# A change to a kernel

A Trainium2 kernel in Tile. Each change is traced through the code before it is run; then its result is given, and at the end why.

## The inputs

From the reference program:

~~~python
D_MODEL = 1024
BATCH = 1
SEQ = 1024
DEPTH = 2
DEC_BATCH = 8
DEC_SEQ = 4
PAST_LEN = 1024
PAGE_SIZE = 128
N_BRANCH = 4
BRANCH_W = D_MODEL // 2
POOL_WINDOWS = (2, 4, 8, 16)
POOL_GROUPS = len(POOL_WINDOWS)
POOL_GC = BRANCH_W // POOL_GROUPS
POOL_BUF = max(POOL_WINDOWS) - 1
SCONV_K = 3
CCONV_K = 31
HEAD_DK = 64
HEAD_DV = 2 * HEAD_DK
N_HEADS = BRANCH_W // HEAD_DV
ATTN_SCALE = HEAD_DK ** -0.5
ROPE_THETA = 10000.0
Q_BLOCK = 128
EPS = 1e-6
IN_SIZES = (BRANCH_W, 3 * BRANCH_W, 2 * BRANCH_W, N_HEADS * 2 * HEAD_DK, N_HEADS * 2 * HEAD_DK, N_HEADS * HEAD_DV, N_BRANCH * BRANCH_W, N_BRANCH * D_MODEL)
N_IN = sum(IN_SIZES)
kernel_name = 'hybrid_pool_conv_diffattn_step'
_drawn_inputs = setup_inputs
def setup_inputs(seed: int = 0) -> dict:
    key = jax.random.key(seed)
    ks = iter(jax.random.split(key, 32))
    def nrm(shape, sc):
        return jax.random.normal(next(ks), shape, jnp.float32) * sc
    n_pages = PAST_LEN // PAGE_SIZE
    n_used = DEC_BATCH * n_pages
    n_pool = n_used + n_used // 4
    page_table = jax.random.permutation(next(ks), n_pool)[:n_used].reshape(DEC_BATCH, n_pages).astype(jnp.int32)
    return {
        'x_prompt': nrm((BATCH, SEQ, D_MODEL), 1.0),
        'x_sample': nrm((DEC_BATCH, DEC_SEQ, D_MODEL), 1.0),
        'cache_k': nrm((DEPTH, n_pool, PAGE_SIZE, N_HEADS, 2, HEAD_DK), 1.0),
        'cache_v': nrm((DEPTH, n_pool, PAGE_SIZE, N_HEADS, HEAD_DV), 1.0),
        'page_table': page_table,
        'state_pool': nrm((DEPTH, DEC_BATCH, POOL_BUF, BRANCH_W), 1.0),
        'state_sconv': nrm((DEPTH, DEC_BATCH, SCONV_K - 1, BRANCH_W), 1.0),
        'state_cconv': nrm((DEPTH, DEC_BATCH, CCONV_K - 1, BRANCH_W), 0.5),
        'c_prompt': nrm((BATCH, D_MODEL), 1.0),
        'c_sample': nrm((DEC_BATCH, D_MODEL), 1.0),
        'w_ada': nrm((DEPTH, D_MODEL, 3 * D_MODEL), 0.5 * D_MODEL ** -0.5),
        'b_ada': nrm((DEPTH, 3 * D_MODEL), 0.01),
        'g_pre': 1.0 + nrm((DEPTH, D_MODEL), 0.05),
        'g_post': 1.0 + nrm((DEPTH, D_MODEL), 0.05),
        'w_in': nrm((DEPTH, D_MODEL, N_IN), D_MODEL ** -0.5),
        'w_pool': nrm((DEPTH, POOL_GROUPS, POOL_GC, POOL_GC), POOL_GC ** -0.5),
        'pool_scale': 1.0 + nrm((DEPTH, BRANCH_W), 0.1),
        'w_sconv': nrm((DEPTH, SCONV_K, BRANCH_W), SCONV_K ** -0.5),
        'w_cconv': nrm((DEPTH, CCONV_K, BRANCH_W), CCONV_K ** -0.5),
        'b_cconv': nrm((DEPTH, BRANCH_W), 0.01),
        'g_cnorm': 1.0 + nrm((DEPTH, BRANCH_W), 0.05),
        'b_cnorm': nrm((DEPTH, BRANCH_W), 0.01),
        'lambda_qk': nrm((DEPTH, 4, HEAD_DK), 0.1),
        'g_subln': 1.0 + nrm((DEPTH, HEAD_DV), 0.05),
        'w_branch': nrm((DEPTH, N_BRANCH, BRANCH_W, D_MODEL), BRANCH_W ** -0.5),
        'w_o': nrm((DEPTH, D_MODEL, D_MODEL), D_MODEL ** -0.5),
    }
def setup_inputs(seed=0):
    import zlib
    import numpy as np
    out = dict(_drawn_inputs(seed))
    spreads = {}
    factors = {'g_post': 2.696,
     'b_cconv': 8.0,
     'g_cnorm': 6.752,
     'b_cnorm': 59.437,
     'lambda_qk': 7.467,
     'g_subln': 6.191,
     'pool_scale': 4.757}
    for name, (base, spread) in spreads.items():
        noise = np.random.default_rng([zlib.crc32(name.encode()), seed]).standard_normal(out[name].shape)
        drawn = base * np.exp(spread * noise) if base else spread * noise
        out[name] = __import__('jax').numpy.asarray(drawn.astype(out[name].dtype))
    for name, factor in factors.items():
        out[name] = (out[name] * factor).astype(out[name].dtype)
    return out
~~~

## The kernel

This version passes the check below. Parts that the changes do not touch are left out, as marked.

~~~python
import math
from collections import deque
from contextlib import ExitStack
import concourse.bass as bass
import concourse.tile as tile
from concourse import mybir
from concourse._compat import with_exitstack
F32 = mybir.dt.float32
F32R = mybir.dt.float32r
BF16 = mybir.dt.bfloat16
I32 = mybir.dt.int32
AF = mybir.ActivationFunctionType
# ... lines 13 to 15 left out
D = 1024
SEQ = 1024
DEPTH = 2
NB = 8
NT = 4
NS = NB * NT
T = SEQ + NS
TB = T // 3
NPR = SEQ - 2 * TB
KC = D // P
HD = 64
NH = 4
PAST = 1024
PAGE = 128
NPG = PAST // PAGE
# ... lines 31 to 35 left out
O_A, O_B, O_C, O_HB = 0, 512, 1024, 1536
O_VAL, O_GL = 2048, 2560
O_Q, O_K, O_V = 3072, 3584, 4096
O_MG, O_MRG = 4608, 6656
BR_A, BR_B, BR_C, BR_D = 0, 1, 2, 3
MERGE_ORDER = (BR_A, BR_B, BR_D, BR_C)
def layer_units():
    at = lambda o, i: ("in", o + i * P)
    kvq = lambda h: [at(O_K, h), at(O_V, h), at(O_Q, h)]
    mgd = lambda h: at(O_MG + BR_D * 512, h)
    mgb = lambda c: at(O_MG + BR_B * 512, c)
    c_, h_, b_ = (lambda c, o=o: at(o, c) for o in (O_C, O_HB, O_B))
    gl = lambda c: [at(O_GL, c), at(O_VAL, c)]
# ... lines 49 to 62 left out
VEC = {}
# ... lines 64 to 69 left out
CST = {}
# ... lines 71 to 76 left out
def step_kernel(ctx, tc, xT, wst, wada, kc, vc, ptab, stp, sts, stc, cT, vecs, wpool, lamqk, cst, rope,
                y_o, k_o, v_o, pp_o, sp_o, cp_o, ps_o, ss_o, cs_o):
    nc = tc.nc
    ve, sc, gp, te, sp = nc.vector, nc.scalar, nc.gpsimd, nc.tensor, nc.sync
# ... lines 81 to 88 left out
    LEFT, RIGHT = "left", "right"
# ... lines 90 to 108 left out
    hv = const("hv", DEPTH, 14)
# ... lines 110 to 127 left out
    def cv(name, l, i=0, n=1):
        o, _ = VEC[name]
# ... lines 130 to 134 left out
    class Ring:
        def __init__(self, pool, nst, nhl):
            self.pool, self.nst, self.nhl = pool, nst, nhl
            self.q, self.fin, self.st, self.hl = [], [], {}, {}
            self.nd = self.ns = 0
        def add(self, src):
            self.q.append(src)
            self.fin.append(False)
            return len(self.q) - 1
        def pump(self, upto, eng=None):
            while True:
                while self.nd < min(len(self.q), self.ns + self.nst):
                    t = self.pool("wst", 1024, bufs=self.nst)
                    sp.dma_start(out=t, in_=self.q[self.nd])
                    self.st[self.nd] = t
                    self.nd += 1
                i = self.ns
                if i >= self.nd or i > upto or (i >= self.nhl and not self.fin[i - self.nhl]):
                    return
                st = self.st.pop(i)
                hi, lo = self.pool("whi", 1024, bufs=self.nhl), self.pool("wlo", 1024, bufs=self.nhl)
                sc.activation(out=R(hi), in_=st, func=AF.Copy)
                (eng or ve).tensor_tensor(out=R(lo), in0=st, in1=hi, op=ALU.subtract)
                self.hl[i] = (hi, lo)
                self.ns += 1
        def get(self, i, k=KC):
            assert i in self.hl, (i, self.ns, self.nd)
            return self.hl[i]
        def done(self, i, eng=None, ahead=2):
            self.fin[i] = True
            del self.hl[i]
# ... lines 166 to 175 stand in the diff
            pr.append((wh[:, k], xh[:, k, c0:c0 + n]))
            pr.append((wh[:, k], xl[:, k, c0:c0 + n]))
            pr.append((wl[:, k], xh[:, k, c0:c0 + n]))
        return pr
    side, fill, later, nxt = deque(), deque(), deque(), deque()
    def step_side(n=1):
        for _ in range(n):
            while side:
                try:
                    next(side[0])
# ... lines 186 to 191 stand in the diff
    def step_fill(n):
        for _ in range(n):
            if fill:
                fill.popleft()[1]()
    def drain_fill(tag=None):
        while fill and (tag is None or any(t == tag for t, _ in fill)):
            fill.popleft()[1]()
    def after_item():
        while later:
            later.popleft()()
        while nxt:
            later.append(nxt.popleft())
# ... lines 204 to 207 left out
        sc.activation(out=ct2, in_=ct, func=AF.Tanh, scale=0.5)
        ve.scalar_tensor_tensor(out=ct2, in0=ct2, scalar=1.0, in1=ct, op0=ALU.add, op1=ALU.mult)
        ve.tensor_scalar(out=ct2, in0=ct2, scalar1=0.5, scalar2=None, op0=ALU.mult)
        ve.tensor_copy(out=R(scs[:, :, 0:9]), in_=ct2)
        ve.tensor_tensor(out=R(scs[:, :, 9:18]), in0=ct2, in1=scs[:, :, 0:9], op=ALU.subtract)
    def ada_unit(ring, idx, kq, acc):
        hi, lo = ring.get(idx)
        for k2 in range(2):
            k = kq * 2 + k2
            for w in (hi, lo):
                te.matmul(out=acc[:18, :], lhsT=R(scs[:, k]), rhs=R(w[:, k2 * 512:(k2 + 1) * 512]),
                          start=k == 0 and w is hi, stop=k == 7 and w is lo)
        ring.done(idx, ahead=3)
    def ada_close(l, n, acc, m18):
        pb = ms(72).rearrange("p (a b) -> p a b", b=18)
        for j in range(4):
            sc.activation(out=m18, in_=acc[:18, j * P:(j + 1) * P], func=AF.Copy)
            te.transpose(out=pb[:, j], in_=m18, identity=ident[:18, :18])
        m = modT[l][:, 4 * n:4 * n + 4]
        sc.activation(out=adat, in_=pb[:, :, 9:18], func=AF.Copy)
        ve.tensor_tensor(out=m, in0=pb[:, :, 0:9], in1=adat, op=ALU.add)
        ve.tensor_tensor(out=m, in0=m, in1=cv("b_ada", l, 4 * n, 4).unsqueeze(2).to_broadcast([P, 4, 9]), op=ALU.add)
    def make_A(l):
        g = cv("g_pre", l, 0, 8).unsqueeze(2).to_broadcast([P, 8, 9])
        ve.scalar_tensor_tensor(out=Am, in0=modT[l][:, 8:16], scalar=1.0, in1=g, op0=ALU.add, op1=ALU.mult)
    def make_G(l):
        g = cv("g_post", l, 0, 8).unsqueeze(2).to_broadcast([P, 8, 9])
        ve.tensor_tensor(out=GG, in0=modT[l][:, 16:24], in1=g, op=ALU.mult)
# ... lines 236 to 242 left out
        pb = ms(n)
        te.matmul(out=pb, lhsT=ones, rhs=ssq, start=True, stop=True)
        sc.activation(out=out, in_=pb, func=AF.Sqrt, bias=epsc, scale=scale)
        ve.reciprocal(out=out, in_=out)
# ... lines 247 to 255 left out
    def norm_apply(l, b, x, t, rs, hh, hl):
        cl = slice(b * TB, (b + 1) * TB)
        n = npr(b)
        ve.tensor_tensor(out=t, in0=x, in1=rs.unsqueeze(1).to_broadcast([P, KC, TB]), op=ALU.mult)
# ... lines 260 to 262 left out
        for k in range(KC):
            ve.tensor_scalar(out=t[:, k, :n], in0=t[:, k, :n], scalar1=Am[:, k, 0:1], scalar2=modT[l][:, k, 0:1],
                             op0=ALU.mult, op1=ALU.add)
            if k % 4 == 3:
                s = slice(k - 3, k + 1)
                sc.activation(out=R(hh[:, s, cl]), in_=t[:, s], func=AF.Copy)
                ve.tensor_tensor(out=R(hl[:, s, cl]), in0=t[:, s], in1=hh[:, s, cl], op=ALU.subtract)
    def setup():
        sp.dma_start(out=vec, in_=vecs)
        sp.dma_start(out=pt, in_=ptab)
        gp.memset(ones, 1.0)
        gp.memset(epsc, EPS)
        ve.tensor_copy(out=identb, in_=ident)
        ve.tensor_copy(out=maskb, in_=cc("mask"))
        ve.tensor_copy(out=maskdb, in_=cc("maskdec", 64))
        ve.tensor_copy(out=R(shr), in_=cc("shift"))
    def setup_lambda(l, lq):
        lam_init = 0.8 - 0.6 * math.exp(-0.3 * l)
        sp.dma_start(out=lq, in_=lamqk[l].unsqueeze(0).to_broadcast([P, 4, HD]))
        ve.tensor_tensor(out=lq[:, 0:2], in0=lq[:, 0::2], in1=lq[:, 1::2], op=ALU.mult)
        ve.tensor_reduce(out=lamt[:, 0:2], in_=lq[:, 0:2], axis=AX.X, op=ALU.add)
        sc.activation(out=lamt[:, 2:4], in_=lamt[:, 0:2], func=AF.Exp)
        ve.tensor_tensor(out=lamt[:, 0:1], in0=lamt[:, 3:4], in1=lamt[:, 2:3], op=ALU.subtract)
        ve.tensor_scalar(out=nlam[l], in0=lamt[:, 0:1], scalar1=-lam_init, scalar2=None, op0=ALU.add)
# ... lines 287 to 289 left out
        for o, name, f, w in ((0, "pool_scale", 0.5, 4), (4, "g_cnorm", 0.5, 4), (8, "b_cnorm", 0.5, 4),
                              (12, "g_subln", 0.5 * (1.0 - lam_init), 1)):
            ve.tensor_scalar(out=hv[:, l, o:o + w], in0=cv(name, l, 0, w), scalar1=f, scalar2=None, op0=ALU.mult)
    ada_q, ada_tail = deque(), deque()
    def layer(l, pos, h, near, far):
        hh, hl, hpool = h
# ... lines 296 to 298 left out
        def drive(units, sides=1, fills=(0,), order=None):
            items = order or [(u, b) for u in range(len(units)) for b in range(3)]
            left = {u: 3 for u in range(len(units))}
            for n, (u, b) in enumerate(items):
                key, ev = units[u]
# ... lines 304 to 310 stand in the diff
                if left[u] == 0:
# ... lines 312 to 318 stand in the diff
        knew, qsv = ep("knew", NH, NS), ep("qsv", NH, NS)
        vnew, gds = ep("vnew", NH, P, rows=NS), ep("gds", NH, NS)
        wn, fin, sqd, qf, rsd = ep("wn", P), ep("fin", 64), ep("sqd", 64), ep("qf", 64), ep("rsd", 64)
        sqs = ep("sqs", 256)
        qp_ = Pool(f"qp{l}", near, reuse_waits="tile")
        cosT, sinT = qp_("cos", T), qp_("sin", T)
        qh, ql, kh, kl = (qp_(n, SEQ) for n in ("qh", "ql", "kh", "kl"))
        vh, vl = qp_("vh", 8, P), qp_("vl", 8, P)
        gd = qp_("gd", T)
        sp.dma_start(out=cosT, in_=rope[0])
        sp.dma_start(out=sinT, in_=rope[1])
        def ev_rope(h, is_k):
            dh, dl = (kh, kl) if is_k else (qh, ql)
            st = {}
            def ev(b, pb):
                if b == 0:
                    t = qp_("rop", 4 * TB) if is_k or h else qp_("tbb", T)
# ... lines 336 to 343 stand in the diff
                n = npr(b)
                cp = slice(b * TB, b * TB + n)
                sc.activation(out=R(dh[:, cp]), in_=rr[:, :n], func=AF.Copy)
                ve.tensor_tensor(out=R(dl[:, cp]), in0=rr[:, :n], in1=dh[:, cp], op=ALU.subtract)
                if is_k:
                    gp.dma_start(out=k_o[l, h, :, c], in_=rr)
                if b == 2:
                    sc.activation(out=(knew if is_k else qsv)[:, h], in_=rr[:, n:], func=AF.Copy)
            return ev
        def ev_v(h):
            st = {}
            def tr(t0, t1):
                def f():
                    vcm = st["t"]
# ... lines 358 to 363 left out
                    sc.activation(out=R(vh[:, t0:t1]), in_=pb[:, :n], func=AF.Copy)
                    ve.tensor_tensor(out=R(vl[:, t0:t1]), in0=pb[:, :n], in1=vh[:, t0:t1], op=ALU.subtract)
                    if t1 == 8:
                        sc.activation(out=vnew[:, h], in_=pb[:NS, 3], func=AF.Copy)
                        vdone[h] = True
                return f
            def ev(b, pb):
                if b == 0:
                    st["t"] = ep("ms", T)
                vcm = st["t"]
                c = slice(b * TB, (b + 1) * TB)
                sc.activation(out=vcm[:, c], in_=pb, func=AF.Copy)
                gp.dma_start(out=v_o[l, h, :, c], in_=vcm[:, c])
                nxt.append(tr((0, 2, 5)[b], (2, 5, 8)[b]))
            return ev
        def ev_gate_d(h):
            def ev(b, pb):
                th = qp_("bth", TB, bufs=2)
                sc.activation(out=th, in_=pb, func=AF.Tanh, scale=0.5)
                ve.scalar_tensor_tensor(out=gd[:, b * TB:(b + 1) * TB], in0=th, scalar=1.0, in1=pb, op0=ALU.add, op1=ALU.mult)
                if b == 2:
                    sc.activation(out=gds[:, h], in_=gd[:, SEQ:], func=AF.Copy)
            return ev
        def attn(h):
            E = [[ep(f"e{2 * i + j}", 1024) for j in range(2)] for i in range(2)]
            wt = [ep(f"e{4 + i}", 4, 256) for i in range(4)]
            od, msq = ep("od", 1056), ep("ms", T)
            def wtp(lo, k):
                return wt[2 * lo + k // 4][:, k % 4]
            def a_part(qb):
                n = (qb + 1) * P
                q0 = qb * P
                s = sml[:, qb % 4]
                S = [psS(f"s{j}", 1024) for j in range(2)]
                for j in range(2):
                    r = slice(64 * j, 64 * j + 64)
                    q1 = slice(q0, q0 + P)
                    for c0 in range(0, n, 512):
                        w = min(512, n - c0)
                        wp_ = max(w, 256)
                        out = S[j][:, c0:c0 + wp_]
                        ks = slice(c0, c0 + wp_)
                        gemm(out, [(qh[r, q1], kh[r, ks]), (qh[r, q1], kl[r, ks])], last=False)
# ... lines 407 to 412 stand in the diff
                for j in range(2):
                    sc.activation(out=E[qb % 2][j][:, :n], in_=S[j][:, :n], func=AF.Exp, bias=s[:, 2 + j:3 + j], scale=0.125,
                                  accum_out=s[:, 4 + j:5 + j])
                ve.reciprocal(out=s[:, 6:8], in_=s[:, 4:6])
                ve.tensor_scalar(out=s[:, 7:8], in0=s[:, 7:8], scalar1=nlam[l], scalar2=None, op0=ALU.mult)
                e0, e1 = E[qb % 2][0][:, :n], E[qb % 2][1][:, :n]
                ve.tensor_scalar(out=e0, in0=e0, scalar1=s[:, 6:7], scalar2=None, op0=ALU.mult)
                ve.scalar_tensor_tensor(out=e0, in0=e1, scalar=s[:, 7:8], in1=e0, op0=ALU.mult, op1=ALU.add)
            def t_part(qb):
                e0 = E[qb % 2][0]
                if qb % 2 == 0:
                    for lo in range(2):
                        gp.memset(wtp(lo, qb + 1)[:, 0:P], 0.0)
                c = slice((qb % 2) * P, (qb % 2) * P + P)
                for k0 in range(0, qb + 1, 4):
                    n = min(4, qb + 1 - k0)
                    pb = ms().rearrange("p (a b) -> p a b", b=P)
                    for k in range(n):
                        te.transpose(out=pb[:, k], in_=e0[:, (k0 + k) * P:(k0 + k + 1) * P], identity=ident)
                    hi, lo = wt[k0 // 4][:, :n, c], wt[2 + k0 // 4][:, :n, c]
                    sc.activation(out=R(hi), in_=pb[:, :n], func=AF.Copy)
                    ve.tensor_tensor(out=R(lo), in0=pb[:, :n], in1=hi, op=ALU.subtract)
            def pv(s):
                pb = ms(256)
                pr = []
                for k in range(2 * s + 2):
                    pr += [(vh[:, k], wtp(0, k)), (vh[:, k], wtp(1, k)), (vl[:, k], wtp(0, k))]
                gemm(pb, pr)
                sc.activation(out=od[:, s * 256:s * 256 + 256], in_=pb, func=AF.Copy)
                sc.activation(out=sqs, in_=pb, func=AF.Square)
            def stat(s):
# ... lines 444 to 460 stand in the diff
            for i in range(4):
                c = slice(i * 256, i * 256 + 256)
                ve.reciprocal(out=m[:, c], in_=m[:, c])
                ve.tensor_tensor(out=o[:, c], in0=o[:, c], in1=m[:, c], op=ALU.mult)
                ve.scalar_tensor_tensor(out=o[:, c], in0=o[:, c], scalar=hv[:, l, 12:13], in1=gd[:, c], op0=ALU.mult, op1=ALU.mult)
# ... lines 466 to 480 stand in the diff
            def strided(t, rows, o, dims):
                f = t[rows]
# ... lines 483 to 489 stand in the diff
                for j in range(2):
                    r = slice(64 * j, 64 * j + 64)
                    src = qsv[r, 2 * p + i].rearrange("p (t b) -> p b t", b=NB)
                    dst = [strided(qp[i], r, x * 64 + j * 32, [[132, 8], [1, 4]]) for x in range(2)]
# ... lines 494 to 515 stand in the diff
            yield
# ... lines 517 to 522 stand in the diff
            osb = dsm[:, 768:1024]
            pr = [pt_[64 * x:64 * x + 64] for x in range(2)]
            for x in range(2):
                for hf in range(2):
                    c = slice(hf * 512, hf * 512 + 512)
                    pb = ms()
# ... lines 529 to 535 stand in the diff
                h = 2 * p + x
                gp.memset(qf, 0.0)
                for j in range(2):
# ... lines 539 to 544 left out
            for x in range(2):
# ... lines 546 to 548 left out
                sc.activation(out=pe[:, 1024:1056], in_=Sn, func=AF.Copy)
# ... lines 550 to 552 left out
                ve.reciprocal(out=s[:, 4:5], in_=s[:, 2:3])
                ve.tensor_tensor(out=s[:, 4:5], in0=s[:, 4:5], in1=lamrow[l][r], op=ALU.mult)
                ve.tensor_scalar(out=pe, in0=pe, scalar1=s[:, 4:5], scalar2=None, op0=ALU.mult)
# ... lines 556 to 563 stand in the diff
                pb = ms().rearrange("p (a b) -> p a b", b=64)
                idx = ident[64 * x:64 * x + 64, 64 * x:64 * x + 64]
                for i in range(8):
                    te.transpose(out=pb[:, i], in_=pr[x][:, i * P:(i + 1) * P], identity=idx)
                sc.activation(out=tmpd, in_=pb[:, :, 32:64], func=AF.Copy)
# ... lines 569 to 571 left out
                sc.activation(out=tmpd[:NS, 0], in_=pn[:, 32:64], func=AF.Copy)
                ve.tensor_tensor(out=wn[:NS, 32 * x:32 * x + 32], in0=pn[:, 0:32], in1=tmpd[:NS, 0], op=ALU.add)
            def pads(pg):
                w = qp[pg % 2]
                dst = [strided(w, slice(0, P), n * 64, [[32, 2], [132, 8], [1, 4]]) for n in range(2)]
                src = wd[:, :, pg].rearrange("p x (b q) -> p x b q", q=NT)
# ... lines 578 to 603 stand in the diff
            for x in range(2):
                te.matmul(out=pb[:, 32 * x:32 * x + 32], lhsT=osb[:, x * P:(x + 1) * P], rhs=cc("sel")[:, 32 * x:32 * x + 32],
                          start=x == 0, stop=x == 1, skip_group_check=True)
            sc.activation(out=fin, in_=pb, func=AF.Copy)
            sc.activation(out=sqd, in_=pb, func=AF.Square)
            yield
            rstd_of(sqd, rsd, 1.0 / P, 64)
            ve.tensor_tensor(out=fin, in0=fin, in1=rsd, op=ALU.mult)
            ve.scalar_tensor_tensor(out=fin, in0=fin, scalar=hv[:, l, 12:13],
# ... lines 613 to 619 left out
        def ev_bc(c):
            def ev(b, pb):
                if b == 0:
                    bt["u"] = qp_("rop", 4 * TB)[:, :1074]
                    gp.memset(bt["u"][:, 0:2], 0.0)
                    sp.dma_start(out=bt["u"][:, 1026:1042], in_=sts[l, :, c])
                for d_, s_ in ub_cols(b):
                    sc.activation(out=bt["u"][:, d_], in_=pb[:, s_], func=AF.Copy)
            return ev
        def ev_bh(c):
            def ev(b, pb):
                u = bt["u"]
                if b == 0:
                    bt["t"] = qp_("tbb", T)
# ... lines 634 to 655 left out
        def ev_gate_b(c):
            def ev(b, pb):
                th = qp_("bth", TB, bufs=2)
# ... lines 659 to 667 left out
        kvq = lambda h: [win(O_K, h, ev_rope(h, True)), win(O_V, h, ev_v(h)), win(O_Q, h, ev_rope(h, False))]
        mgd = lambda h: win(O_MG + BR_D * 512, h, ev_gate_d(h))
        mgb = lambda c: win(O_MG + BR_B * 512, c, ev_gate_b(c))
        uc_, uh, ub = (lambda c: win(O_C, c, ev_bc(c))), (lambda c: win(O_HB, c, ev_bh(c))), (lambda c: win(O_B, c, ev_bb(c)))
        psm["M"] = None
        drive(kvq(0), order=[(u, b) for b in range(2) for u in range(3)] + [(u, 2) for u in range(3)])
        side.append(attn(0))
        drive([mgd(0), uc_(0), uh(0), ub(0)])
        drain_side()
        drive(kvq(1))
        side.append(attn(1))
# ... lines 679 to 685 stand in the diff
        drain_side()
        drive(kvq(3))
        side.append(attn(3))
        drive([mgd(3), mgb(2), uc_(3), uh(3)])
# ... lines 690 to 696 stand in the diff
        sg = gpool("sg", T)
        def ev_gl(c):
# ... lines 699 to 703 left out
        def ev_val(c):
            st = {}
            def ev(b, pb):
                if b == 0:
                    drain_fill(c - 2)
                    st["u"] = cpool("uc", 1326)
                    gp.memset(st["u"][:, 0:30], 0.0)
                    sp.dma_start(out=st["u"][:, 1054:1294], in_=stc[l, :, c])
                u = st["u"]
# ... lines 713 to 721 left out
        def conv(c, u):
            w = lambda k: cv("w_cconv", l, c * 31 + k)
            st = {}
            def samples():
                a = st["a"] = cpool("acc", T)
# ... lines 727 to 733 left out
            def tap(k):
                def f():
                    a = st["a"][:, 0:SEQ]
# ... lines 737 to 740 left out
                    if k == 30:
                        gp.dma_start(out=csp[l, c], in_=st["a"])
                return f
            fill.append((c, samples))
            for k in range(31):
# ... lines 746 to 752 stand in the diff
        psm["S"] = None
        yp = Pool(f"yp{l}", near, reuse_waits="tile")
        yh, yl = yp("yh", 4, T), yp("yl", 4, T)
# ... lines 756 to 758 left out
        sp.dma_start(out=wps, in_=wpool[l])
        wps4 = wps.rearrange("p (g n) -> p g n", g=4)
        sc.activation(out=R(wph), in_=wps4, func=AF.Copy)
        ve.tensor_tensor(out=R(wpl), in0=wps4, in1=wph, op=ALU.subtract)
        u_a, ga, d32 = mx("ua", 1191), mx("ga", T), mx("d32", T)
        s_a = [mx("sa", 1191), mx("sb", 1191)]
        dh, dl = mx("dh", T), mx("dl", T)
# ... lines 766 to 771 left out
        def ev_a(c):
            def ev(b, pb):
                if b == 0:
                    gp.memset(u_a[:, 0:15], 0.0)
                    sp.dma_start(out=u_a[:, 1039:1159], in_=stp[l, :, c])
                n = npr(b)
                sc.activation(out=u_a[:, 15 + b * TB:15 + b * TB + n], in_=pb[:, :n], func=AF.Copy)
                if b == 2:
                    sc.activation(out=u_a[:, 1159:1191], in_=pb[:, n:], func=AF.Copy)
                    gp.dma_start(out=pp_o[l, :, c], in_=u_a[:, 1024:1039])
                    gp.dma_start(out=ps_o[l, :, c], in_=u_a[:, 1071:1191])
                    side.append(pool(c))
            return ev
        def pool(c):
            cur, lo = u_a, 0
            for m in range(c + 1):
                st = 1 << m
                nx = s_a[(c - m) % 2]
                lo += st
                a0 = 1039 + 8 * lo
                gp.tensor_tensor(out=nx[:, lo:1039], in0=cur[:, lo:1039], in1=cur[:, lo - st:1039 - st], op=ALU.add)
                gp.tensor_tensor(out=nx[:, a0:1191], in0=cur[:, a0:1191], in1=cur[:, a0 - 8 * st:1191 - 8 * st], op=ALU.add)
                cur = nx
            o_, _ = CST["ptab"]
            gp.tensor_tensor(out=cur[:, 15:30], in0=cur[:, 15:30], in1=cs[:, o_ + 15 * c:o_ + 15 * c + 15], op=ALU.mult)
            for (d0, d1), s0 in (((0, SEQ), 15), ((SEQ, T), 1159)):
                n = d1 - d0
                ve.scalar_tensor_tensor(out=d32[:, d0:d1], in0=cur[:, s0:s0 + n], scalar=1.0 / (2 << c), in1=u_a[:, s0:s0 + n],
# ... lines 800 to 806 stand in the diff
                cl = slice(b * TB, (b + 1) * TB)
                gemm(pb, [(wph[:, c], dh[:, cl]), (wph[:, c], dl[:, cl]), (wpl[:, c], dh[:, cl])])
                g = ga[:, cl]
                ve.scalar_tensor_tensor(out=g, in0=pb, scalar=hv[:, l, c:c + 1], in1=g, op0=ALU.mult, op1=ALU.mult)
                sc.activation(out=R(yh[:, c, cl]), in_=g, func=AF.Copy)
                ve.tensor_tensor(out=R(yl[:, c, cl]), in0=g, in1=yh[:, c, cl], op=ALU.subtract)
            yield
        mga = lambda c: win(O_MG + BR_A * 512, c, ev_gate_a(c))
        ua = lambda c: win(O_A, c, ev_a(c))
        def aa(c):
            drain_side()
            drive([mga(c), ua(c)], 1, FR)
        aa(0)
        drive(gl(2), 1, FR)
        aa(1)
        drive(gl(3), 1, FR)
# ... lines 823 to 826 left out
        while fill and fill[0][1].__name__ == "samples" or sum(t == 3 for t, _ in fill) == 32:
# ... lines 828 to 831 left out
        mg = mp("mg", KC, T)
        m18 = mp("m18", P, rows=18)
        lnp = None
        def ada_side():
            while ada_tail:
                ada_tail.popleft()()
            if ada_q:
# ... lines 839 to 843 left out
                if kq == 3:
                    ada_tail.append(lambda: ada_close(l_, n, acc, m18))
# ... lines 846 to 849 left out
        def reload(c, which):
            r = lnp("rld", T, bufs=2)
            sp.dma_start(out=r, in_=ysp[2 * l + which, c])
            sc.activation(out=R(yh[:, c]), in_=r, func=AF.Copy)
            ve.tensor_tensor(out=R(yl[:, c]), in0=r, in1=yh[:, c], op=ALU.subtract)
        def layernorm():
            for b in range(3):
                cl = slice(b * TB, (b + 1) * TB)
# ... lines 858 to 875 stand in the diff
                    sc.activation(out=t[:, c], in_=x[:, c], func=AF.Tanh, bias=hv[:, l, 8 + c:9 + c], scale=hv[:, l, 4 + c:5 + c])
                    ve.tensor_scalar(out=x[:, c], in0=x[:, c], scalar1=cv("g_cnorm", l, c), scalar2=cv("b_cnorm", l, c),
# ... lines 878 to 884 stand in the diff
                if b == 0:
                    st["x"] = lnp("rld", T, bufs=2)
                    sp.dma_start(out=st["x"], in_=csp[l, c])
                cl = slice(b * TB, (b + 1) * TB)
                th = lnp("ls1", TB) if b % 2 else lnp("ls2", TB)
                x = st["x"][:, cl]
# ... lines 891 to 893 left out
                sc.activation(out=R(yh[:, c, cl]), in_=x, func=AF.Copy)
                ve.tensor_tensor(out=R(yl[:, c, cl]), in0=x, in1=yh[:, c, cl], op=ALU.subtract)
            return ev
        split = {}
        def split_merged(d):
            if not split:
                split["h"], split["l"] = hpool("hh", KC, T), hpool("hl", KC, T)
            mh, ml = split["h"], split["l"]
            sc.activation(out=R(mh[:, d]), in_=mg[:, d], func=AF.Copy, scale=0.5)
            ve.scalar_tensor_tensor(out=R(ml[:, d]), in0=mg[:, d], scalar=0.5, in1=mh[:, d], op0=ALU.mult, op1=ALU.subtract)
        for mi, n in enumerate(MERGE_ORDER):
            if n == BR_C:
                drain_side()
                for c in range(4):
                    drive([win(O_MG + BR_C * 512, c, ev_gate_c(c))])
            if n == BR_D:
                side.append(layernorm())
            for dp in range(4):
                ths = [mp(f"th{x}", T) for x in range(2)]
                for x in range(2):
                    drive([win(O_MRG + n * D, 2 * dp + x, ev_mrg(ths[x]))], 1, FR)
                    ada_side()
                i = pos[("br", n, dp)]
                wh, wl = (w.rearrange("p (x k n) -> p x k n", x=2, k=4) for w in rmain.get(i))
# ... lines 918 to 951 left out
        last = l + 1 == DEPTH
# ... lines 953 to 956 left out
        for b in range(3):
            cl = slice(b * TB, (b + 1) * TB)
            n = npr(b)
            ob, xb = op("ob", KC, TB), op("xb", KC, TB)
            sp.dma_start(out=xb, in_=(xT if l == 0 else xmid)[b])
            sq, ssq, rs1 = op("sq", 2, TB), op("ssq", TB), op("rs1", 1, TB)
            for d in range(KC):
                i = pos[("wo", b, d)]
                wh, wl = weights(i)
                pb = mm()
                gemm(pb, three(wh, wl, mh, ml, KC, b * TB, TB))
                sc.activation(out=ob[:, d], in_=pb, func=AF.Copy)
# ... lines 969 to 974 left out
            ve.tensor_tensor(out=ob, in0=ob, in1=rs1[:, 0].unsqueeze(1).to_broadcast([P, KC, TB]), op=ALU.mult)
# ... lines 976 to 978 left out
            for d in range(KC):
                ve.scalar_tensor_tensor(out=xb[:, d, :n], in0=ob[:, d, :n], scalar=GG[:, d, 0:1], in1=xb[:, d, :n],
                                        op0=ALU.mult, op1=ALU.add)
            if not last:
# ... lines 983 to 989 left out
        op.close()
        psM.close()
        psm["M"] = None
        hpool.close()
        return None if last else nh
    with tc.manual_schedule():
        h0 = Pool("h0", LEFT, reuse_waits="tile")
        h = (h0("hh", KC, T), h0("hl", KC, T), h0)
        su = Pool("su", LEFT, reuse_waits="tile")
        ct, ct2 = su("ct", KC, 9), su("ct2", KC, 9)
        sp.dma_start(out=ct, in_=cT)
        sp.dma_start(out=cs, in_=cst)
# ... lines 1002 to 1006 left out
        xb0 = [su(f"x{b}", KC, TB) for b in range(3)]
        for b in range(3):
            sp.dma_start(out=xb0[b], in_=xT[b])
# ... lines 1010 to 1015 left out
        for l in range(DEPTH):
            po = {}
            for i_, u in enumerate(UNITS[:NU - NWO]):
                po[u] = rmain.add(wst[l, i_])
                if l == 0 and u[0] == "in" and u[1] >= O_MRG:
                    l_, n, kq = adas.pop(0)
                    ada_q.append((rmain.add(wada[l_, n, kq]), l_, n, kq))
# ... lines 1023 to 1025 left out
            pos.append(po)
# ... lines 1027 to 1044 left out
        sides = (LEFT, RIGHT)
# ... lines 1046 to 1056 left out
def _consts():
# ... lines 1058 to 1065 left out
    rr, cl = np.arange(64), np.arange(32)
# ... lines 1067 to 1069 left out
    for hl in range(2):
# ... lines 1071 to 1127 left out
def _unlayout(o):
    import numpy as np
    yt = o[0].transpose(0, 3, 2, 1).reshape(T, D)
# ... lines 1131 to 1141 left out
_INS = ["xT", "wst", "wada", "kc", "vc", "ptab", "stp", "sts", "stc", "cT", "vecs", "wpool", "lamqk", "cst", "rope"]
def kernel(**inputs):
    import numpy as _np
    import concourse.bacc as _bacc
    import concourse.tile as _tile
    from concourse import mybir as _mybir
    from concourse.bass_utils import run_bass_kernel_spmd as _run
# ... lines 1149 to 1151 left out
    for name in _INS:
        a = _np.ascontiguousarray(laid[name])
        arrays[f"in_{name}_dram"] = a
        args.append(nc.dram_tensor(f"in_{name}_dram", a.shape, _mybir.dt.from_np(a.dtype), kind="ExternalInput").ap())
    for i, shape in enumerate(_OUT_SHAPES):
        args.append(nc.dram_tensor(f"out_{i}_dram", shape, F32, kind="ExternalOutput").ap())
    with _tile.TileContext(nc) as tc:
        step_kernel(tc, *args)
    r = _run(nc, [arrays], core_ids=[0])
    return _unlayout([r.results[0][f"out_{i}_dram"] for i in range(len(_OUT_SHAPES))])
~~~

## The check

Each version is built for the chip and then run in the instruction-level simulator with its race detector on. The run must end, and the outputs must be finite and agree with the reference within bounds. A version can fail by a data race, a semaphore race, a deadlock, NaN or inf, wrong values, a read of memory that it has not written, or a refusal by the build. The simulator fills memory that was never written with NaN and refuses most reads of bytes that still belong to an earlier tile. Tile gives a tile its slot at its first write; tiles of one tag take their slots in the order in which the code first writes them, while other ready work may be reordered; a deadlock over slots is found when the kernel is built.

## Change 1, to the kernel above

~~~diff
--- before.py
+++ after.py
@@ -166,10 +166,12 @@
             self.pump(i + ahead, eng)
     NST, NHL = 2, 3
     rmain = Ring(wp, NST, NHL)
-    def gemm(out, pairs, first=True, last=True):
+    def gemm(out, pairs, first=True, last=True, hook=None):
         n = len(pairs)
         for i, (lh, rh) in enumerate(pairs):
             te.matmul(out=out, lhsT=R(lh), rhs=R(rh), start=first and i == 0, stop=last and i == n - 1)
+            if hook and i % 8 == 7 and i < n - 1:
+                hook()
     def three(wh, wl, xh, xl, nk, c0, n):
         pr = []
         for k in range(nk):
@@ -186,6 +188,9 @@
                     break
                 except StopIteration:
                     side.popleft()
+    def skip(n):
+        for _ in range(n):
+            yield
     def drain_side():
         while side:
             step_side()
@@ -304,7 +309,7 @@
                 i = pos[key]
                 wh, wl = weights(i)
                 pb = mm()
-                gemm(pb, three(wh, wl, hh, hl, KC, b * TB, TB))
+                gemm(pb, three(wh, wl, hh, hl, KC, b * TB, TB), hook=step_side if sides else None)
                 left[u] -= 1
                 ev(b, pb)
                 after_item()
@@ -312,7 +317,8 @@
                     rmain.done(i)
                 elif order:
                     rmain.pump(i + 2)
-                step_side(sides)
+                if sides:
+                    step_side()
                 step_fill(fills[n % len(fills)])
         ep = Pool(f"ep{l}", near, reuse_waits="tile")
         psS = psm["S"] = Pool(f"psS{l}", space=bass.MemoryType.PSUM)
@@ -336,8 +342,10 @@
                     st["t"] = t.rearrange("p (a b) -> p a b", b=TB)
                 sw, rr = st["t"][:, 2 + b % (2 if is_k or h else 1)], st["t"][:, b % 2]
                 c = slice(b * TB, (b + 1) * TB)
-                for g in range(4):
-                    sc.activation(out=sw[32 * (g ^ 1):32 * (g ^ 1) + 32], in_=pb[32 * g:32 * g + 32], func=AF.Copy)
+                sc.activation(out=rr, in_=pb, func=AF.Copy)
+                halves = [t.rearrange("(a g p) n -> g a p n", a=2, g=2) for t in (sw, rr)]
+                for g in range(2):
+                    sc.dma_start(out=halves[0][g], in_=halves[1][1 - g])
                 ve.tensor_tensor(out=rr, in0=pb, in1=cosT[:, c], op=ALU.mult)
                 gp.tensor_tensor(out=sw, in0=sw, in1=sinT[:, c], op=ALU.mult)
                 ve.tensor_tensor(out=rr, in0=rr, in1=sw, op=ALU.add)
@@ -407,6 +415,8 @@
                         if c0 + w == n:
                             te.matmul(out=S[j][:, q1], lhsT=identb, rhs=maskb, start=False, stop=False)
                         gemm(out, [(ql[r, q1], kh[r, ks])], first=False)
+                    if j == 0:
+                        yield
                 for j in range(2):
                     ve.tensor_reduce(out=s[:, j:j + 1], in_=S[j][:, :n], axis=AX.X, op=ALU.max)
                     ve.tensor_scalar(out=s[:, 2 + j:3 + j], in0=s[:, j:j + 1], scalar1=-0.125, scalar2=None, op0=ALU.mult)
@@ -444,17 +454,21 @@
                 pb = ms(256)
                 te.matmul(out=pb, lhsT=ones, rhs=sqs, start=True, stop=True)
                 ve.tensor_copy(out=msq[:, s * 256:s * 256 + 256], in_=pb)
-            a_part(0); yield
-            a_part(1); yield
-            t_part(0); a_part(2); yield
-            t_part(1); a_part(3); yield
-            pv(0); t_part(2); a_part(4); yield
-            stat(0); t_part(3); a_part(5); yield
-            pv(1); t_part(4); a_part(6); yield
-            stat(1); t_part(5); a_part(7); yield
-            pv(2); t_part(6); yield
-            stat(2); t_part(7); yield
-            pv(3); yield
+            for qb in range(10):
+                if qb >= 4 and qb % 2 == 0:
+                    pv(qb // 2 - 2)
+                if qb >= 5 and qb % 2 == 1:
+                    stat(qb // 2 - 2)
+                if qb >= 2:
+                    t_part(qb - 2)
+                    yield
+                if qb < 8:
+                    yield from a_part(qb)
+                    yield
+            yield
+            pv(3)
+            yield
+            yield
             stat(3)
             m, o = msq[:, :SEQ], od[:, :SEQ]
             sc.activation(out=m, in_=m, func=AF.Sqrt, bias=epsc, scale=1.0 / P)
@@ -466,15 +480,18 @@
             gp.dma_start(out=ysp[2 * l + 1, h, :, 0:SEQ], in_=o)
         def decode(p):
             kst, khi, klo = ([ep(f"e{2 * j + i}", 1024) for i in range(2)] for j in range(3))
+            kst.append(ep("od", 1056)[:, 0:1024])
+            if p == 0:
+                kst.append(qp_("gd", T)[:, 0:1024])
             qp = [ep(f"e{6 + i}", NB, P) for i in range(2)]
             S = [psS(f"s{x}", 1024) for x in range(2)]
             def load(i, pages, cache):
                 for j, (b, pg) in enumerate(pages):
                     r = sp.value_load(pt[0:1, b * NPG + pg:b * NPG + pg + 1], min_val=0, max_val=NPOOL - 1)
-                    sp.dma_start(out=kst[i % 2][:, j * 256:(j + 1) * 256],
+                    sp.dma_start(out=kst[i % len(kst)][:, j * 256:(j + 1) * 256],
                                  in_=cache[l][bass.ds(r, 1), p].rearrange("a p n -> p (a n)"))
             def split(i):
-                st, hi, lo = kst[i % 2], khi[i % 2], klo[i % 2]
+                st, hi, lo = kst[i % len(kst)], khi[i % 2], klo[i % 2]
                 sc.activation(out=R(hi), in_=st, func=AF.Copy)
                 ve.tensor_tensor(out=R(lo), in0=st, in1=hi, op=ALU.subtract)
                 return hi, lo
@@ -483,7 +500,8 @@
                 return bass.AP(tensor=f.tensor, offset=f.offset + o, ap=[f.ap[0], *dims])
             ktile = [[(b, 4 * hf + j) for j in range(4)] for b in range(NB) for hf in range(2)]
             vtile = [[(4 * bh + j, pg) for j in range(4)] for pg in range(NPG) for bh in range(2)]
-            for i in range(2):
+            ns = len(kst)
+            for i in range(ns):
                 load(i, ktile[i], kc)
             for i in range(2):
                 gp.memset(qp[i], 0.0)
@@ -494,22 +512,26 @@
                     sc.activation(out=R(dst[0]), in_=src, func=AF.Copy)
                     ve.tensor_tensor(out=R(dst[1]), in0=src, in1=dst[0], op=ALU.subtract)
             yield
-            cur = split(0)
-            load(2, ktile[2], kc)
+            cur = {}
+            def ahead(i, tiles, cache):
+                if i < 16:
+                    cur[i] = split(i)
+                    if i + ns < 16:
+                        load(i + ns, tiles[i + ns], cache)
+            ahead(0, ktile, kc)
+            yield
+            ahead(1, ktile, kc)
+            yield
             yield
             for i in range(16):
                 b, hf = divmod(i, 2)
-                parts = [t.rearrange("p (g x n) -> p g x n", g=4, x=2) for t in cur]
-                if i + 1 < 16:
-                    cur = split(i + 1)
-                    if i + 3 < 16:
-                        load(i + 3, ktile[i + 3], kc)
+                parts = [t.rearrange("p (g x n) -> p g x n", g=4, x=2) for t in cur[i]]
                 for x in range(2):
                     for n, w in enumerate(parts):
                         te.matmul(out=S[x][:, hf * 512:hf * 512 + 512], lhsT=R(qp[x][:, b]), rhs=R(w[:, :, x]),
                                   start=b == 0 and n == 0, stop=b == NB - 1 and n == 1)
-                if i % 2:
-                    yield
+                ahead(i + 2, ktile, kc)
+                yield
             for x in range(2):
                 sc.activation(out=R(khi[x][64:128]), in_=S[x][64:128, :], func=AF.Copy)
                 sc.activation(out=kst[x][0:64], in_=S[x][0:64, :], func=AF.Copy)
@@ -517,6 +539,7 @@
             while not all(vdone[:2 * p + 3]):
                 yield
             pt_ = ep("od", 1056)
+            del kst[2]
             dsm = ep("ms", T)
             wd = dsm[:, 0:512].rearrange("p (x g n) -> p x g n", x=2, g=8)
             tmpd = dsm[:, 512:768].rearrange("p (g n) -> p g n", g=8)
@@ -529,7 +552,9 @@
                     te.matmul(out=pb, lhsT=R(shr[64:128]), rhs=R(khi[x][64:128, c]), start=True, stop=True)
                     ve.tensor_tensor(out=pr[x][:, c], in0=kst[x][0:64, c], in1=pb[:64], op=ALU.add)
             yield
-            for i in range(2):
+            ns = len(kst) + 1
+            kst.append(None)
+            for i in range(ns - 1):
                 load(i, vtile[i], vc)
             Sn_ = ms(64)
             for x in range(2):
@@ -556,8 +581,9 @@
             gp.memset(qp[0], 0.0)
             gp.memset(qp[1], 0.0)
             gp.memset(wn, 0.0)
-            cur = split(0)
-            load(2, vtile[2], vc)
+            ahead(0, vtile, vc)
+            yield
+            ahead(1, vtile, vc)
             yield
             yield
             for x in range(2):
@@ -578,26 +604,26 @@
                 sc.activation(out=R(dst[0]), in_=src, func=AF.Copy)
                 ve.tensor_tensor(out=R(dst[1]), in0=src, in1=dst[0], op=ALU.subtract)
                 return w
-            nw = pads(0)
+            kst[-1] = ep("od", 1056)[:, 0:1024]
+            load(ns - 1, vtile[ns - 1], vc)
+            nw = [pads(0), pads(1)]
+            yield
             yield
             O = psS("s0", 1024)[:, 0:256]
             te.matmul(out=O, lhsT=wn[:NS], rhs=vnew[:, 2 * p:2 * p + 2].rearrange("p a b -> p (a b)"), start=True, stop=False)
             for i in range(16):
                 pg, bh = divmod(i, 2)
-                parts, w = cur, nw
-                if i + 1 < 16:
-                    cur = split(i + 1)
-                    if i + 3 < 16:
-                        load(i + 3, vtile[i + 3], vc)
-                    if bh:
-                        nw = pads(pg + 1)
+                parts = cur[i]
+                w = nw[pg % 2]
                 for j in range(4):
                     b = 4 * bh + j
                     for n, v in enumerate(parts):
                         te.matmul(out=O, lhsT=R(w[:, b]), rhs=R(v[:, j * 256:(j + 1) * 256]), start=False,
                                   stop=i == 15 and j == 3 and n == 1)
-                if i % 2:
-                    yield
+                ahead(i + 2, vtile, vc)
+                if bh and pg + 2 < NPG:
+                    nw[pg % 2] = pads(pg + 2)
+                yield
             sc.activation(out=osb, in_=O, func=AF.Copy)
             yield
             pb = ms(64)
@@ -679,7 +705,7 @@
         drive([mgd(1), mgb(0), uc_(1), uh(1)])
         drain_side()
         side.append(decode(0))
-        drive(kvq(2) + [ub(1), mgb(1)], sides=2)
+        drive(kvq(2) + [ub(1), mgb(1)])
         drain_side()
         side.append(attn(2))
         drive([mgd(2), uc_(2), uh(2), ub(2)])
@@ -690,7 +716,7 @@
         drain_side()
         side.append(decode(1))
         vdone.append(True)
-        drive([ub(3), mgb(3)], sides=2)
+        drive([ub(3), mgb(3)])
         qp_.close()
         cpool = Pool(f"cp{l}", far, bufs=2, reuse_waits="tile")
         gpool = Pool(f"gp{l}", far, reuse_waits="tile")
@@ -746,7 +772,7 @@
                 fill.append((c, tap(k)))
         FR = (1, 2)
         gl = lambda c: [win(O_GL, c, ev_gl(c)), win(O_VAL, c, ev_val(c))]
-        drive(gl(0) + gl(1), 2, FR)
+        drive(gl(0) + gl(1), 1, FR)
         drain_side()
         ep.close()
         psS.close()
@@ -800,7 +826,7 @@
                                         op0=ALU.mult, op1=ALU.subtract)
             sc.activation(out=R(dh), in_=d32, func=AF.Copy)
             ve.tensor_tensor(out=R(dl), in0=d32, in1=dh, op=ALU.subtract)
-            for _ in range(min(3 + c, 5)):
+            for _ in range(3 * min(3 + c, 5)):
                 yield
             for b in range(3):
                 pb = ms(TB)
@@ -858,18 +884,16 @@
                 x, t = lnp("lx", 4, TB), lnp("lt", 4, TB)
                 s1, s2 = lnp("ls1", TB), lnp("ls2", TB)
                 sp.dma_start(out=x, in_=csp[l, :, :, cl].rearrange("c p n -> p c n"))
-                yield
-                yield
+                yield from skip(6)
                 ve.tensor_reduce(out=s1, in_=x.rearrange("p k n -> p n k"), axis=AX.X, op=ALU.add)
-                yield
+                yield from skip(3)
                 pb = ms(TB)
                 te.matmul(out=pb, lhsT=ones, rhs=s1, start=True, stop=True)
                 ve.scalar_tensor_tensor(out=x, in0=pb.unsqueeze(1).to_broadcast([P, 4, TB]), scalar=-1.0 / 512, in1=x,
                                         op0=ALU.mult, op1=ALU.add)
                 sc.activation(out=t, in_=x, func=AF.Square)
                 ve.tensor_reduce(out=s2, in_=t.rearrange("p k n -> p n k"), axis=AX.X, op=ALU.add)
-                yield
-                yield
+                yield from skip(6)
                 rstd_of(s2, s2, 1.0 / 512)
                 ve.tensor_tensor(out=x, in0=x, in1=s2.unsqueeze(1).to_broadcast([P, 4, TB]), op=ALU.mult)
                 for c in range(4):
@@ -878,7 +902,7 @@
                                      op0=ALU.mult, op1=ALU.add)
                 ve.scalar_tensor_tensor(out=x, in0=t, scalar=1.0, in1=x, op0=ALU.add, op1=ALU.mult)
                 gp.dma_start(out=csp[l, :, :, cl].rearrange("c p n -> p c n"), in_=x)
-                yield
+                yield from skip(3)
         def ev_gate_c(c):
             st = {}
             def ev(b, pb):
~~~

### Trace

1. Hunks in order.
- `gemm` gains `hook`, called after every eighth matmul; `skip` is added; `drive` passes `step_side` as the hook.
- `ev_rope` replaces four ACT copies by a copy into `rr` plus two ACT-queue DMAs from `rr` to `sw`.
- `a_part` becomes a generator with a yield between `j` values, and the attention schedule becomes a loop over `qb`.
- `decode`: `kst` grows from two stages to three (tag `od`), and to four for p = 0 (tag `gd` of `qp_`); `split`, `load`, `ahead`, `cur` and `nw` are re-indexed; the `od` stage is dropped and re-taken around `pt_`.
- Side counts and yields are rescaled in `drive`, `pool` and `layernorm`.

2. The hook. `three` gives 3·KC = 24 pairs, so `i % 8 == 7 and i < n - 1` fires at i = 7 and 15, and the final `step_side()` makes three steps per item. Can a side step damage the open group in `pb`? By the Trainium skill's PSUM page, `first_mm` clears bits over one bank and the written quadrants only. Side work writes `ms()` and `psS` tiles, while `pb` comes from `mm()`; separate live PSUM tiles have separate banks. The side's own `gemm` calls carry no hook, so the running generator is not re-entered. Closed by `hook=None` as the default.

3. Attention loop. qb = 0, 1: only `a_part`. qb = 2: `t_part(0)`, then `a_part(2)` rewrites `E[0]`, which `t_part(0)` has already read. qb = 4: `pv(0)` precedes `t_part(2)`, which overwrites `wt`; `t_part(0)` and `t_part(1)` ran at qb = 2 and 3. qb = 5: `stat(0)` reads `sqs` before `pv(1)` at qb = 6 rewrites it. qb = 8 does `pv(2)`, `t_part(6)`; qb = 9 does `stat(2)`, `t_part(7)`; then `pv(3)` and `stat(3)`. `s` rotates by `qb % 4`. The yield in `a_part` falls after the j = 0 group, whose scores stay in `S[0]`. No fault.

4. Decode K phase, p = 0: `kst` = e0, e1, od, gd, so ns = 4. Loads 0 to 3 go first; `ahead(0)` splits stage 0 and loads tile 4 into it; `ahead(1)` loads tile 5. At trip i = 0, matmuls read `cur[0]` (`khi[0]`), then `ahead(2)` rewrites `khi[0]`: read before write. Trip 11 calls `ahead(13)`, and 13 + 4 = 17 is out, so no load. Trip 13 calls `ahead(15)`; trips 14 and 15 call with 16 and 17, which do nothing. For p = 1, ns = 3 and the modulus follows `len(kst)`. Indices agree.

5. The `od` stage. Its last read is a K-phase `split`, before `pt_ = ep("od", 1056)` is written. `del kst[2]` leaves e0, e1, gd for p = 0, or e0, e1 for p = 1. Then ns = len + 1 and `kst.append(None)`; loads cover ns − 1 stages. Is `None` touched? For p = 1, `ahead(0)` loads 3 into stage 0 and `ahead(1)` loads 4 into stage 1; for p = 0 they load 4 and 5 into stages 0 and 1. Tile ns − 1 is loaded after `kst[-1] = ep("od", 1056)[:, 0:1024]`, behind the transposes that read `pr`. Old tiles of this tag are finished before the new one is first written. Closed.

6. V phase. `nw = [pads(0), pads(1)]`; trip i = 1 (pg 0, bh 1) reads `nw[0]`, then writes `pads(2)` into the same `qp[0]`. Trip 11 builds `pads(7)`; trips 13 and 15 fail `pg + 2 < NPG`. Order is right.

7. The `gd` stage. Who owns that slot? The layer does `gd = qp_("gd", T)` once, with `qp_` made without `bufs=2`, unlike `cpool`. `decode(0)` runs `kst.append(qp_("gd", T)[:, 0:1024])`, another tile of the same tag. Nothing rebinds the layer's `gd`. Its first write is `load(3, ktile[3], kc)`, after `attn(1)` is drained.

8. Is the first `gd` tile dead at that point? It has been written by `mgd(0)` and `mgd(1)` and read by `attn(0)` and `attn(1)`. After `decode(0)` the code still runs `drive([mgd(2), uc_(2), uh(2), ub(2)])`, whose `ev_gate_d` has `out=gd[:, b * TB:(b + 1) * TB]` on the first handle. `attn(2)`, `mgd(3)` and `attn(3)` use it again through `in1=gd[:, c]`. So the first tile lives on past the second tile's whole life.

9. Consequence with one slot: the second tile's load waits for release of the first, and release depends on every access to the first, including `attn(3)`. These stand behind `drain_side()` for `decode(0)`. The sync queue, which also carries the weight loads `sp.dma_start(out=t, in_=self.q[self.nd])`, stands at load 3; later projections need those weights, and `mgd(2)` cannot run. The wait closes on itself, under the written order of `tc.manual_schedule()`. The body of `Pool` is left out; a wrapper that returned the same tile again would make this plain aliasing. But `self.pool("wst", 1024, bufs=self.nst)` and the deferred re-taking of `od` read as a fresh tile per call.

10. `ev_rope`. `"(a g p) n -> g a p n"` gives each DMA dims a (step 64 partitions), p (step one partition), n. The Trainium skill's DMA page says an SBUF-side pattern whose non-leading dim steps whole partitions builds and runs but mis-addresses. By that page it is a second fault; whether the simulator shows it, the Trainium skill does not say. The order among the ACT copy, the DMAs and the rewrite of `rr` is tracked by tile accesses.

11. Remaining places: `pool`, `layernorm` and `skip` only change yield counts, and `drain_side` finishes any remainder. The `vdone` wait still holds `dsm` back until head 2's V transposes are done.

12. Ranking: the `gd` slot cycle comes first, since it is met when the kernel is built and on every order. The forecast is a deadlock over the `gd` slot, with the unseen `Pool` body as the main doubt.

Verdict before the run: it deadlocks (chance of passing: 14 in 100).

### Result

The version deadlocked.

~~~text
DeadlockException: Deadlock detected!
Tile gd_t_2630 (needed by I-2764, InstDMACopy from kernel.py::491) is waiting for a slot of tag 'gd' of pool 'qp0' (bufs=1); all of that tag's slots are held by gd_t_489.
If the tiles on a line above must be live at the same time, raise bufs= for their tag or give some of them another tag.
  line 1182, in kernel: with _tile.TileContext(nc) as tc:
~~~

## Trying a fix

Steps 7 to 9 found it: gd_t_489 is the layer's gd, gd_t_2630 is decode(0)'s fourth stage, and bufs=1 leaves one slot. The stage must borrow the layer's handle, idle until mgd(2). Step 10's DMA addressing, a separate fault, is mended with four 32-partition copies.

~~~diff
--- before.py
+++ after.py
@@ -344,7 +344,6 @@
                 c = slice(b * TB, (b + 1) * TB)
                 sc.activation(out=rr, in_=pb, func=AF.Copy)
-                halves = [t.rearrange("(a g p) n -> g a p n", a=2, g=2) for t in (sw, rr)]
-                for g in range(2):
-                    sc.dma_start(out=halves[0][g], in_=halves[1][1 - g])
+                for g in range(4):
+                    sc.dma_start(out=sw[32 * (g ^ 1):32 * (g ^ 1) + 32], in_=rr[32 * g:32 * g + 32])
                 ve.tensor_tensor(out=rr, in0=pb, in1=cosT[:, c], op=ALU.mult)
                 gp.tensor_tensor(out=sw, in0=sw, in1=sinT[:, c], op=ALU.mult)
@@ -483,5 +482,5 @@
             kst.append(ep("od", 1056)[:, 0:1024])
             if p == 0:
-                kst.append(qp_("gd", T)[:, 0:1024])
+                kst.append(gd[:, 0:1024])
             qp = [ep(f"e{6 + i}", NB, P) for i in range(2)]
             S = [psS(f"s{x}", 1024) for x in range(2)]
~~~

No second gd tile is made, so nothing waits for that slot. attn(1) is drained before the first borrowed load and decode(0) before mgd(2) rewrites gd; accesses to one tile are ordered. The space total stays. The four copies keep dim 0 as the partition. The risk is a fault the deadlock hid, in the deferred od stage or the finer interleaving of side work; it weighs less than the cure. Chance of passing: 83 in 100.

The patched version passed the check.

The run confirms that `kst.append(gd[:, 0:1024])` ends the wait for a slot and that the outputs agree; the patched version was not run on a chip. The patch cures the fault and keeps the fourth stage and the finer side steps. It gives up the form with two DMAs per block in `ev_rope`. That hunk was not run alone, so the pass proves neither that it was needed nor how the old pattern behaves. Keeping the second tile and rebinding `gd` to a fresh tile after `decode(0)` is drained would be another place for a fix.

## Why change 1 failed

The rule that decides the case comes from Tile, and the message confirms it here: a slot is free only after its tile's last access. In the kernel before the change, `decode` staged only in e0 and e1, so the layer's `gd` was the one tile of its tag in that pool and no second tile waited for its slot.

What makes the loan safe is the drained order: the last use of `gd` before it is in `attn(1)`, and the next write after it is in `mgd(2)`.

On a chip. The build stops while the instructions are being ordered, so no program exists and nothing reaches a chip.

The trace in hindsight. The forecast was right. Steps 7 to 9 decided it. The message settles the doubt over the left-out `Pool` body in step 9: the call gives a fresh tile, and bufs is 1.

Step 2 rests on the left-out bodies of `mm` and `ms`. Step 8 has `mgd(3)` use `gd` through `in1=gd[:, c]`; only the attention heads read it there, while `mgd(3)` writes it through `out=` in `ev_gate_d`. Step 9's chain through the weight loads on the sync queue is not named by the message.

Step 10's second fault, the two DMAs with partition steps in a later dim, was not run. The patched version replaces them with four DMAs whose dim 0 is the partition, so its pass does not show what the simulator would have made of the old pattern.

To carry over. When a change borrows a pool tag as extra staging space, count the tag's slots: if all are held, one of the tiles in them must be able to have its last access before the new tile's first write. A handle taken once and used by later heads keeps its slot occupied; if it is idle meanwhile, stage in that handle itself, or raise `bufs` where there is space.
